# A change to a kernel

A Trainium2 kernel in raw Bass. Each change is traced through the code before it is run; then its result is given, and at the end why.

## The inputs

From the reference program:

~~~python
D_MODEL = 1024
BATCH = 1
SEQ = 512
DEPTH = 1
DEC_BATCH = 8
DEC_SEQ = 4
PAST_LEN = 2048
PAGE_SIZE = 128
HEAD_DIM = 64
H_SB = 8
H_DIL = 8
D_SB = H_SB * HEAD_DIM
D_DIL = H_DIL * HEAD_DIM
DIL_CONFIGS = ((128, 1), (512, 4), (2048, 16))
DIL_SPAN = 128
WIN_MAX = 2048
Q_BLOCK = 128
ROPE_THETA = 10000.0
SB_BIAS_INIT = -6.0
PEER_HEADS = 8
PEER_NKEYS = 128
PEER_N = PEER_NKEYS * PEER_NKEYS
PEER_DKEY = 256
PEER_TOPK = 16
PEER_TOKEN_BLOCK = 256
DN_ALPHA = (2.0 * DEPTH) ** 0.25
DN_BETA = (8.0 * DEPTH) ** -0.25
LN_EPS = 1e-5
kernel_name = 'hybrid_stickbreak_dilated_peer_step'
_drawn_inputs = setup_inputs
def setup_inputs(seed: int = 0) -> dict:
    key = jax.random.key(seed)
    ks = jax.random.split(key, 20)
    n_pages = PAST_LEN // PAGE_SIZE
    n_used = DEC_BATCH * n_pages
    n_pool = n_used + n_used // 4
    page_table = jax.random.permutation(ks[0], n_pool)[:n_used].reshape(DEC_BATCH, n_pages).astype(jnp.int32)
    n_buf = min(WIN_MAX, PAST_LEN)
    d_in = 3 * D_SB + 3 * D_DIL
    col_scale = jnp.concatenate([jnp.ones((2 * D_SB,)), jnp.full((D_SB,), DN_BETA),
                                 jnp.ones((2 * D_DIL,)), jnp.full((D_DIL,), DN_BETA)])
    w_in = jax.random.normal(ks[1], (D_MODEL, d_in), jnp.float32) * (D_MODEL ** -0.5) * col_scale[None, :]
    w_out = jax.random.normal(ks[2], (D_SB + D_DIL, D_MODEL), jnp.float32) * ((D_SB + D_DIL) ** -0.5) * DN_BETA
    return {
        'x_prompt': jax.random.normal(ks[3], (BATCH, SEQ, D_MODEL), jnp.float32),
        'x_sample': jax.random.normal(ks[4], (DEC_BATCH, DEC_SEQ, D_MODEL), jnp.float32),
        'cache_k_sb': jax.random.normal(ks[5], (n_pool, PAGE_SIZE, H_SB, HEAD_DIM), jnp.float32),
        'cache_v_sb': jax.random.normal(ks[6], (n_pool, PAGE_SIZE, H_SB, HEAD_DIM), jnp.float32) * DN_BETA,
        'page_table': page_table,
        'state_k_win': jax.random.normal(ks[7], (DEC_BATCH, n_buf, H_DIL, HEAD_DIM), jnp.float32),
        'state_v_win': jax.random.normal(ks[8], (DEC_BATCH, n_buf, H_DIL, HEAD_DIM), jnp.float32) * DN_BETA,
        'w_in': w_in,
        'w_out': w_out,
        'sb_logit_bias': SB_BIAS_INIT + 0.1 * jax.random.normal(ks[17], (H_SB,), jnp.float32),
        'ln1_g': 1.0 + 0.02 * jax.random.normal(ks[9], (D_MODEL,), jnp.float32),
        'ln1_b': 0.02 * jax.random.normal(ks[10], (D_MODEL,), jnp.float32),
        'peer_wq': jax.random.normal(ks[11], (D_MODEL, PEER_HEADS * PEER_DKEY), jnp.float32) * (D_MODEL ** -0.5),
        'peer_subkeys': jax.random.normal(ks[12], (2, PEER_NKEYS, PEER_DKEY // 2), jnp.float32) * ((PEER_DKEY // 2) ** -0.5),
        'peer_u': jax.random.normal(ks[13], (PEER_N, D_MODEL), jnp.float32) * (D_MODEL ** -0.5),
        'peer_v': jax.random.normal(ks[14], (PEER_N, D_MODEL), jnp.float32) * DN_BETA,
        'ln2_g': 1.0 + 0.02 * jax.random.normal(ks[15], (D_MODEL,), jnp.float32),
        'ln2_b': 0.02 * jax.random.normal(ks[16], (D_MODEL,), jnp.float32),
    }
def setup_inputs(seed=0):
    import zlib
    import numpy as np
    out = dict(_drawn_inputs(seed))
    spreads = {}
    factors = {'sb_logit_bias': 8.0, 'ln2_g': 2.86, 'ln2_b': 2.857}
    for name, (base, spread) in spreads.items():
        noise = np.random.default_rng([zlib.crc32(name.encode()), seed]).standard_normal(out[name].shape)
        drawn = base * np.exp(spread * noise) if base else spread * noise
        out[name] = jnp.asarray(drawn.astype(out[name].dtype))
    for name, factor in factors.items():
        out[name] = (out[name] * factor).astype(out[name].dtype)
    return out
~~~

## The kernel

This version passes the check below. Parts that the changes do not touch are left out, as marked.

~~~python
from contextlib import ExitStack
import numpy as np
import concourse.bass as bass
from concourse import mybir
F32 = mybir.dt.float32
F32R = mybir.dt.float32r
I32 = mybir.dt.int32
U32 = mybir.dt.uint32
ALU = mybir.AluOpType
ACT = mybir.ActivationFunctionType
AX_X = mybir.AxisListType.X
P = 128
# ... lines 13 to 15 left out
DB, DT = 8, 4
NS = DB * DT
# ... lines 18 to 20 left out
H, HD = 8, 64
DH = H * HD
NPAIR = H // 2
# ... lines 24 to 37 left out
SCALE = HD ** -0.5
# ... lines 39 to 41 left out
LOWEST = -3.0e38
# ... lines 43 to 45 left out
SET = 4
# ... lines 47 to 49 left out
NEAR = 4
FAR = 3
NW = NEAR + FAR
# ... lines 53 to 105 left out
class Steps:
    def __init__(self, eng, sem):
        self.eng, self.sem, self.base, self.n = eng, sem, 0, 0
    def do(self, ins):
        ins.then_inc(self.sem, 1)
        self.n += 1
    def wait(self, back=0):
        self.eng.wait_ge(self.sem, self.base + (self.n - back))
    def link(self, ins):
        self.do(ins)
        self.wait()
# ... lines 117 to 119 left out
    def leave(self, turns):
        assert self.n - self.start == self.per_turn, (self.n - self.start, self.per_turn)
        self.base, self.n = 0, self.start + turns * self.per_turn
def build(nc, x_prompt, x_sample, cache_k_sb, cache_v_sb, page_table, state_k_win, state_v_win,
# ... lines 124 to 127 left out
    with ExitStack() as ctx:
# ... lines 129 to 142 left out
        def sem(name):
            name = AGAIN.get(name, name)
            if name not in made:
                made[name] = ctx.enter_context(nc.semaphore(name))
            return made[name]
# ... lines 148 to 150 left out
        def open_era(name, cols):
            era.close()
# ... lines 153 to 164 left out
        def bank(b, n=1):
            return psum[:, b * BANK:(b + n) * BANK]
# ... lines 167 to 177 left out
        k_s = {k: take(NPAIR * NS).rearrange("p (c s) -> p c s", c=NPAIR) for k in ("sb", "dil")}
        q_wide = take(NPAIR * DB * NS).rearrange("p (c b n) -> p c b n", c=NPAIR, b=DB)
# ... lines 180 to 184 left out
        k_t = {k: take(NPAIR * N).rearrange("p (c n) -> p c n", c=NPAIR) for k in ("sb", "dil")}
# ... lines 186 to 188 left out
        def end_stage(eng):
            name = eng.engine
            stage[name] = stage.get(name, 0) + 1
            eng.drain().then_inc(over, 1)
            eng.wait_ge(over, 5 * stage[name])
# ... lines 194 to 197 left out
        def await_cleared(eng):
            eng.wait_ge(sem("cleared"), 1)
# ... lines 200 to 203 left out
        def own_steps(eng, name):
            if name not in steps:
                steps[name] = Steps(eng, sem(f"{name}_step"))
# ... lines 207 to 246 left out
        def _(pool):
            def rows_out(tile, prompt, sample, name, ready, value):
# ... lines 249 to 252 left out
                else:
                    for b in range(DB):
# ... lines 255 to 257 left out
            pages = "b t p h d -> p (b t) (h d)"
            rows_out(staged[1], k_sb_prompt.rearrange(pages), k_sb_sample.rearrange("b t h d -> (b t) (h d)"),
# ... lines 260 to 262 left out
            rows_out(v_n["sb"], v_sb_prompt.rearrange(pages), v_sb_sample.rearrange("b t h d -> (b t) (h d)"),
# ... lines 264 to 267 left out
            pool.wait_ge(sem("k_dil_out"), (1 + DB) * 16)
        @part("pe")
        def _(pe):
# ... lines 271 to 284 left out
            def turn(c, tiles):
                if c < 2:
                    pe.wait_ge(sem("proj_copied"), 10 * c + 10)
                else:
                    pe.wait_ge(sem("roped"), c - 1)
                for t in tiles:
                    v = 5 * c + t
                    if v >= 4:
                        pe.wait_ge(sem("qk_copied_dve"), v - 3)
                        if (v - 4) // 5 % 2 == 0:
                            pe.wait_ge(sem("q_copied_act"), 5 * ((v - 4) // 10) + (v - 4) % 5 + 1)
                    r = rows_of(t)
                    for pair in range(NPAIR):
                        last = pe.transpose(bank(4 + v % 4)[:, pair * P:pair * P + r],
                                            staged[c % 2][0:r, t, pair * P:(pair + 1) * P], ident[0:r, 0:r])
                    last.then_inc(sem("qk_ready"), 1)
# ... lines 301 to 320 left out
        def _(act):
            for t in range(NT):
                r = rows_of(t)
                for half in range(2):
                    u = 2 * t + half
                    act.wait_ge(sem("x_t_ready"), u + 1)
                    act.activation(x_r[:, 0, 4 * half:4 * half + 4, t * P:t * P + r],
                                   bank(u % 4).rearrange("p (k n) -> p k n", k=4)[:, :, 0:r], ACT.Copy)\
                        .then_inc(sem("x_high"), 1)
            act.wait_ge(sem("staged_cleared"), 7)
            def w_high(g):
                if g < NG_IN:
                    for e in range(2):
# ... lines 334 to 336 left out
                        act.activation(w_in_r[g % 2][:, 0, 4 * e:4 * e + 4, :], w_sb[e], ACT.Copy).then_inc(sem("w_high"), 1)
            def q_copy(c):
                kind = GROUPS[c].split("_")[1]
                for t in range(NT):
# ... lines 341 to 343 left out
                    src = bank(4 + v % 4).rearrange("p (c n) -> p c n", c=NPAIR)[0:64, :, 0:r]
                    act.activation(q_z[kind].rearrange("p (c e) n -> p c e n", e=2)[0:64, :, 0, t * P:t * P + r],
                                   src, ACT.Copy).then_inc(sem("q_copied_act"), 1)
            w_high(0)
            w_high(1)
            for c in range(len(GROUPS)):
# ... lines 350 to 355 left out
                for g in (2 * c, 2 * c + 1):
                    for t in range(NT):
                        u = NT * g + t
                        act.wait_ge(sem("proj_ready"), u + 1)
                        act.activation(proj_out(c, g % 2, t), bank(u % 4)[0:rows_of(t), 0:WC], ACT.Copy)\
# ... lines 361 to 365 left out
        def _(dve):
# ... lines 367 to 374 left out
            def qk_copy(c):
                kind = GROUPS[c].split("_")[1]
                for t in range(NT):
# ... lines 378 to 380 left out
                    src = bank(4 + v % 4).rearrange("p (c n) -> p c n", c=NPAIR)[:, :, 0:r]
# ... lines 382 to 387 left out
            def rope(c):
# ... lines 389 to 394 left out
                st.do(dve.tensor_tensor(ta, x1, cos, ALU.mult))
                st.link(dve.tensor_tensor(tb, x2, sin, ALU.mult))
                st.do(dve.tensor_tensor(rope_a, rope_a, rope_b, ALU.subtract))
                st.link(dve.tensor_tensor(x1, x1, sin, ALU.mult))
                st.link(dve.tensor_tensor(tb, x2, cos, ALU.mult))
                st.link(dve.tensor_tensor(x2, x1, tb, ALU.add))
# ... lines 401 to 429 left out
            st.link(dve.memset(q_wide, 0.0))
            dve.wait_ge(sem("sample_apart"), 4)
            for pair in range(NPAIR):
# ... lines 433 to 441 left out
        work_era.close()
# ... lines 443 to 460 left out
        def _(pool):
            pool.wait_ge(sem("v_sb_out"), 2 * 16)
            pool.wait_ge(sem("v_dil_out"), (1 + DB) * 16)
# ... lines 464 to 505 left out
        def _(act):
            st = own_steps(act, "act")
            def log_part(h):
# ... lines 509 to 512 left out
                st.link(act.activation(e, sb_z[h % 3], ACT.Abs))
                st.link(act.activation(e, e, ACT.Exp, scale=-1.0))
                act.activation(e, e, ACT.Ln, bias=1.0).then_inc(sem("sb_log"), 1)
            def out(h):
                act.wait_ge(sem("sb_out"), h + 1)
                act.activation(o_nat[:, :, h * HD:(h + 1) * HD],
                               bank(6 + h % 2)[:, 0:KB * HD].rearrange("p (t d) -> p t d", t=KB), ACT.Copy)\
                    .then_inc(sem("sb_out_copied"), 1)
            log_part(0)
            for h in range(H):
# ... lines 523 to 525 left out
                act.activation(sb_z[h % 3], sb_z[h % 3], ACT.Exp).then_inc(sem("sb_weights"), 1)
# ... lines 527 to 597 left out
        def _(act):
            def exps(h):
                act.wait_ge(sem("dl_neg"), h + 1)
                for qb in range(KB):
                    a = PT_AT[qb] * P
                    x = dl_p[h % 2][:, a:a + (qb + 1) * P]
                    act.activation(x, x, ACT.Exp, bias=dl_neg[h % 2][:, qb:qb + 1],
                                   accum_out=dl_sum[h % 2][:, qb:qb + 1]).then_inc(sem("dl_exp"), 1)
            exps(0)
            for h in range(H):
# ... lines 608 to 612 left out
                act.activation(dl_t[h % 2], bank(4, 3)[:, 0:WIDE], ACT.Copy).then_inc(sem("dl_turned"), 1)
        @part("dve")
        def _(dve):
            dve.wait_ge(sem("counts_in"), 2 * 16)
            def logits(h):
# ... lines 618 to 620 left out
                for qb in range(KB):
                    a, w = PT_AT[qb] * P, (qb + 1) * P
                    dve.tensor_tensor_reduce(out=dl_p[h % 2][:, a:a + w], in0=bank(qb)[:, 0:w], in1=counts[:, qb, 0:w],
                                             scale=SCALE, scalar=LOWEST, op0=ALU.add, op1=ALU.max,
# ... lines 625 to 627 left out
            def scale(h):
# ... lines 629 to 635 left out
            for h in range(H):
# ... lines 637 to 642 left out
                if h >= 1:
                    scale(h - 1)
            scale(H - 1)
# ... lines 646 to 658 left out
        def _(act):
            for u in range(8):
                t, half = u // 2, u % 2
                act.wait_ge(sem("o_t_ready"), u + 1)
                act.activation(o_t[:, 4 * half:4 * half + 4, t * P:(t + 1) * P],
                               bank(u % 4).rearrange("p (c n) -> p c n", c=4), ACT.Copy).then_inc(sem("o_t_copied"), 1)
        for engine in programs:
            programs[engine].append(end_stage)
# ... lines 667 to 674 stand in the diff
        take_in(work_era, "sample", ALL_COLUMNS - SAMPLE - SAMPLE_R - KD * D)
        parts_tensor = work_era.enter_context(nc.sbuf_tensor("sample_parts", [P, SAMPLE_R], F32R))
        at_r = [0]
        def take_s(cols):
# ... lines 679 to 682 left out
        ss_e = take(SW)
        ss_p, ss_c = take(SW + HT), take(SW + HT)
        ss_z = take(SW + HT)
        new_z, new_e, new_p = (take(DB * HT) for _ in range(3))
        mask_sb = take(DB * HT)
        k_turned = [take(DH).rearrange("p (c n) -> p c n", c=NPAIR) for _ in range(2)]
        pv_rows = take(DH)
        PV_N = 2 * HT + 8
        pv_cols = take(NPAIR * PV_N)
        v_parts = [take_s(2 * DH).rearrange("p (x c) -> p x c", x=2) for _ in range(V_PARTS)]
        v_new_r = take_s(2 * DH).rearrange("p (x c) -> p x c", x=2)
        vw = take(NW * DH).rearrange("p (m c) -> p m c", m=NW)
        q_b = take(NPAIR * HT).rearrange("p (c n) -> p c n", c=NPAIR)
        dw_p = take(WK + NS)
        dw_t = take((NW + 1) * HT).rearrange("p (m n) -> p m n", m=NW + 1)
        dw_rows = take(DH)
        window_sb = take(WK)
        fresh_sb = take(DB * NS)
        dw_max, dw_top, dw_sum, dw_inv = (small[0:HT, 128 + 4 * i:129 + 4 * i] for i in range(4))
        dw_max2 = small[0:HT, 129:130]
        wo_tensor = work_era.enter_context(nc.sbuf_tensor("w_out_sb", [P, KD * D], F32))
        wo_sb = wo_tensor[:, :].rearrange("p (k n) -> p k n", k=KD)
        kw = wo_tensor[:, 0:NW * DH].rearrange("p (m c) -> p m c", m=NW)
        kw_t = wo_tensor[:, NW * DH:2 * NW * DH].rearrange("p (c n) -> p c n", c=NPAIR)
        near_rows = [a.rearrange("b (m p) h d -> b p m (h d)", p=P) for a in (state_k_win, state_v_win)]
        far_rows = [a.rearrange("b (m g s) h d -> b m g s (h d)", g=32, s=16) for a in (state_k_win, state_v_win)]
        w_r = take_s(2 * (SW + HT)).rearrange("p (j x n) -> p j x n", j=PAGES + 1, x=2)
        z_pages = ss_z.rearrange("p (j n) -> p j n", j=PAGES + 1)
        cache_k = cache_k_sb.rearrange("g p h d -> g p (h d)")
        cache_v = cache_v_sb.rearrange("g p h d -> g p (h d)")
        def by_b(a):
# ... lines 714 to 731 stand in the diff
                for m in range(FAR):
                    sp.dma_start(to[:, NEAR + m, :], far_rows[x][bass.ds(b, 1), m, :, 0:DT, :]
                                 .rearrange("o g s c -> (o g) s c")).then_inc(sem(name), 16)
            def window_keys(b):
                sp.wait_ge(sem("kw_turned"), b + 1)
                window(b, 0, kw, "kw_in")
            def window_values(b):
                sp.wait_ge(sem("dw_out"), b + 1)
                window(b, 1, vw, "vw_in")
# ... lines 741 to 750 left out
            def turn(b, pages, before):
                for s in range(PAGES):
                    if s < PAGES - K_SLOTS and pages:
                        keys(b, K_SLOTS + s)
                    if s >= PAGES - K_SLOTS and pages and not (isinstance(b, int) and b == DB - 1):
                        keys(b + 1, s - (PAGES - K_SLOTS))
                    if before:
                        for j in range(V_SLOTS) if s == 0 else values_at(s + 1):
# ... lines 759 to 778 stand in the diff
            turn(DB - 1, True, True)
            turn(DB, False, True)
        @part("pe")
        def _(pe):
# ... lines 783 to 786 left out
            pe.drain().then_inc(sem("kw_turned"), 1)
            pe.drain().then_inc(sem("dw_out"), 1)
            pe.drain().then_inc(sem("dw_scores"), 1)
            out = by_b(bank(6)[0:NS, 0:DB * HT])
            for pair in range(NPAIR):
# ... lines 792 to 797 left out
            pe.matmul(bank(7)[:, 0:DB * HT], lhsT=tri, rhs=new_p, start=True, stop=True).then_inc(sem("new_sums"), 1)
            def turn_page(b, j):
                pe.wait_ge(sem(f"k_page_{j % K_SLOTS}"), 32 * b + 16 * (j // K_SLOTS) + 16)
                pe.wait_ge(sem("page_copied"), PAGES * b + j + 1)
                for pair in range(NPAIR):
# ... lines 803 to 805 left out
            def score(b, j):
                if j == 0:
                    pe.wait_ge(sem("seq_logits"), 2 * b + 1)
                pe.wait_ge(sem("page_copied"), PAGES * b + j + 3)
                for pair in range(NPAIR):
                    c = j * HT + pair * 8
                    last = pe.matmul(bank(2)[:, c:c + 8].rearrange("p (e t) -> p e t", e=2), lhsT=k_turned[j % 2][:, pair, :],
# ... lines 813 to 819 stand in the diff
            def weigh(b, j):
                if j == 0:
                    pe.wait_ge(sem("weights_low"), b + 1)
                    pe.wait_ge(sem("seq_rows"), b + 1)
# ... lines 824 to 828 left out
                for x in range(2):
                    last = pe.matmul(bank(5)[0:2 * HT, :], lhsT=w_r[:, j].rearrange("p x n -> p (x n)"), rhs=v[:, x, :],
                                     start=(j == 0 and x == 0), stop=(j == PAGES and x == 1))
                last.then_inc(sem("values_used" if j < PAGES else "seq_out"), 1)
# ... lines 833 to 838 stand in the diff
            def turn_keys(b, m):
                if m == 0:
                    pe.wait_ge(sem("kw_in"), 64 * b + 64)
                    pe.wait_ge(sem("dw_rows"), b + 1)
                else:
                    pe.wait_ge(sem(f"kw_copied_{(m - 1) % 2}"), (4 - (m - 1) % 2) * b + (m - 1) // 2 + 1)
                for pair in range(NPAIR):
                    last = pe.transpose(bank(3)[:, pair * P:(pair + 1) * P], kw[:, m, pair * P:(pair + 1) * P], ident)
                last.then_inc(sem("kw_turned" if m == NW - 1 else "kw_turn"), 1)
            def window_scores(b, ranges):
                if ranges[0][0] == 0:
                    pe.wait_ge(sem("kw_copied_0"), 4 * b + 4)
                    pe.wait_ge(sem("kw_copied_1"), 3 * b + 3)
                    pe.wait_ge(sem("q_b_ready"), b + 1)
                    pe.wait_ge(sem("dw_turned"), b + 1)
                for a, w in ranges:
                    for pair in range(NPAIR):
                        rhs = kw_t[:, pair, a:a + w] if a < WK else k_s["dil"][:, pair, :]
                        last = pe.matmul(bank(6, 2)[0:HT, a:a + w], lhsT=q_b[:, pair, :], rhs=rhs,
                                         start=(pair == 0), stop=(pair == NPAIR - 1))
                if ranges[-1][0] == WK:
                    last.then_inc(sem("dw_scores"), 1)
            def turn_weights(b):
                pe.wait_ge(sem("dw_scaled"), b + 1)
                for m in range(NW + 1):
                    w = P if m < NW else NS
                    last = pe.transpose(bank(6, 2)[0:w, m * P:(m + 1) * P], dw_p[:, m * P:m * P + w], ident)
                last.then_inc(sem("dw_turn"), 1)
            def weigh_window(b, ms):
# ... lines 868 to 870 left out
                for m in ms:
                    v = vw[:, m, :] if m < NW else v_n["dil"][:, 4, :]
                    last = pe.matmul(bank(3)[0:HT, :], lhsT=dw_t[:, m, :], rhs=v, start=(m == 0), stop=(m == NW))
                if ms[-1] == NW:
# ... lines 875 to 903 stand in the diff
                        for j in values_at(s):
                            weigh(b - 1, j)
                if before:
                    weigh(b - 1, PAGES)
                if pages:
                    score(b, PAGES - 1)
                if before:
                    turn_out(b - 1)
            over_sequences(pe, turn)
        @part("pool")
        def _(pool):
            with pool.Fori(0, DB) as b:
                pool.wait_ge(sem("dw_scores"), b + 1)
# ... lines 917 to 919 left out
        def _(act):
            st = own_steps(act, "act")
            act.drain().then_inc(sem("page_copied"), 2)
            act.activation(v_new_r[:, 0, :], v_n["sb"][:, 4, :], ACT.Copy).then_inc(sem("new_v_high"), 1)
            act.wait_ge(sem("new_logits"), 1)
            st.link(act.activation(new_e[0:NS], new_z[0:NS], ACT.Abs))
            st.link(act.activation(new_e[0:NS], new_e[0:NS], ACT.Exp, scale=-1.0))
# ... lines 927 to 932 stand in the diff
                        act.wait_ge(sem("page_scored"), PAGES * b + s + 1)
# ... lines 934 to 961 stand in the diff
                        st.do(act.activation(ss_z[:, 0:SW], ss_z[:, 0:SW], ACT.Exp))
                        act.wait_ge(sem("seq_out"), b)
                        st.wait()
                        act.activation(w_r[:, :, 0, :], z_pages, ACT.Copy)\
                            .then_inc(sem("weights_high"), 1)
                    for j in values_at(s + 1):
                        act.wait_ge(sem("values_used"), PAGES * (b - 1) + j + 1)
                        act.wait_ge(sem(f"v_page_{j % V_SLOTS}"), 16 * PAGES // V_SLOTS * (b - 1) + 16 * (j // V_SLOTS) + 16)
                        act.activation(v_parts[j % V_PARTS][:, 0], v_page[j % V_SLOTS], ACT.Copy).then_inc(sem("page_v_high"), 1)
            over_sequences(act, turn, st, 3)
        @part("dve")
        def _(dve):
            st = own_steps(dve, "dve")
            st.link(dve.tensor_copy(bias_ht, bias.rearrange("p (h o) -> p h o", o=1).to_broadcast([P, H, DT])))
            st.do(dve.memset(new_z, 0.0))
            st.do(dve.memset(new_p, 0.0))
            flat_bias = small[:, 8:40]
            st.do(dve.memset(dw_p, 0.0))
            st.do(dve.memset(dw_rows, 0.0))
            st.do(dve.memset(dw_t, 0.0))
            turned = bank(6, 2).rearrange("p (m n) -> p m n", m=NW + 1)
            dve.wait_ge(sem("masks_in"), 3 * 16)
            st.wait()
            st.link(dve.tensor_tensor(by_b(mask_sb)[0:NS], by_b(mask_sb)[0:NS],
                                      flat_bias[0:NS].rearrange("p (o n) -> p o n", o=1).to_broadcast([NS, DB, HT]), ALU.add))
            st.do(dve.memset(pv_rows, 0.0))
# ... lines 988 to 990 left out
            dve.scalar_tensor_tensor(new_z[0:NS], bank(6)[0:NS, 0:DB * HT], SCALE, mask_sb[0:NS], ALU.mult, ALU.add)\
# ... lines 992 to 996 left out
            dve.tensor_tensor(new_z[0:NS], new_z[0:NS], bank(7)[0:NS, 0:DB * HT], ALU.subtract)\
# ... lines 998 to 1002 left out
            dve.drain().then_inc(sem("seq_stored"), 1)
            dve.drain().then_inc(sem("dw_turned"), 1)
            dve.drain().then_inc(sem("dw_stored"), 1)
            dve.drain().then_inc(sem("dw_rows"), 1)
            def window_logits(b):
                dve.wait_ge(sem("dw_scores"), b + 2)
                st.do(dve.tensor_tensor(dw_p[0:HT, WK:WK + NS], bank(6, 2)[0:HT, WK:WK + NS],
                                        fresh_sb[0:HT, bass.ds(b * NS, NS)], ALU.add))
                dve.tensor_tensor_reduce(out=dw_p[0:HT, 0:WK], in0=bank(6, 2)[0:HT, 0:WK], in1=window_sb[0:HT],
                                         scale=SCALE, scalar=LOWEST, op0=ALU.add, op1=ALU.max, accum_out=dw_max)\
                    .then_inc(sem("dw_logits"), 1)
                st.wait()
                dve.tensor_scalar(dw_p[0:HT, WK:WK + NS], dw_p[0:HT, WK:WK + NS], SCALE, None, ALU.mult)\
                    .then_inc(sem("dw_logits"), 1)
                dve.wait_ge(sem("dw_logits"), 2 * b + 2)
                st.link(dve.tensor_reduce(dw_max2, dw_p[0:HT, WK:WK + NS], AX_X, ALU.max))
                st.link(dve.tensor_tensor(dw_top, dw_max, dw_max2, ALU.max))
                dve.tensor_scalar(dw_top, dw_top, -1.0, None, ALU.mult).then_inc(sem("dw_top"), 1)
            def normalise(b):
                dve.wait_ge(sem("dw_exp"), b + 1)
                dve.reciprocal(dw_inv, dw_sum).then_inc(sem("dw_inverse"), 1)
                dve.wait_ge(sem("dw_inverse"), b + 1)
                dve.tensor_scalar(dw_p[0:HT], dw_p[0:HT], dw_inv, None, ALU.mult).then_inc(sem("dw_scaled"), 1)
            def copy_turned(b):
                dve.wait_ge(sem("dw_turn"), b + 1)
                dve.tensor_copy(dw_t[:, 0:NW, :], turned[:, 0:NW, 0:HT])
                dve.tensor_copy(dw_t[0:NS, NW, :], turned[0:NS, NW, 0:HT]).then_inc(sem("dw_turned"), 1)
            def window_rows(b):
                dve.wait_ge(sem("dw_out"), b + 2)
                dve.tensor_copy(dw_rows[0:HT], bank(3)[0:HT, :]).then_inc(sem("dw_rows"), 1)
            def window_store(b):
                dve.wait_ge(sem("dw_rows_turned"), b + 1)
                out = bank(4, 2)[:, 0:NPAIR * (P + 8)].rearrange("p (c n) -> p c n", c=NPAIR)
                for e in range(2):
                    r = slice(64 * e, 64 * e + 64)
                    dve.tensor_scalar(o_t[r, 4:8, bass.ds(b * DT + SEQ, DT)], out[r, :, e * DT:(e + 1) * DT],
                                      1.0, None, ALU.mult).then_inc(sem("dw_stored"), 1)
            def logits(b):
                dve.wait_ge(sem("page_scored"), PAGES * b + PAGES + 2)
                dve.scalar_tensor_tensor(ss_z[:, 0:SW].rearrange("p (j n) -> p j n", j=PAGES),
                                         bank(2).rearrange("p (j n) -> p j n", j=PAGES), SCALE,
                                         flat_bias.rearrange("p (o n) -> p o n", o=1).to_broadcast([P, PAGES, HT]),
# ... lines 1045 to 1068 stand in the diff
                        st.link(dve.tensor_scalar(ss_p[:, SW:SW + HT], by_b(new_p)[:, bass.ds(b - 1, 1), :]
                                                  .rearrange("p o n -> p (o n)"), 1.0, None, ALU.mult))
                        st.do(dve.tensor_copy(ss_c[:, SW:SW + HT], ss_p[:, SW:SW + HT]))
                        st.link(dve.tensor_tensor(ss_c[:, 0:SW], ss_p[:, 0:SW], ss_p[:, HT:SW + HT], ALU.add))
                        for step in (2, 4, 8, 16):
                            w = SW + HT - step * HT
                            ins = dve.tensor_tensor(ss_c[:, 0:w], ss_c[:, 0:w], ss_c[:, step * HT:SW + HT], ALU.add)
                            if step < 16:
                                st.link(ins)
                            else:
                                ins.then_inc(sem("seq_suffix"), 1)
                    if s == SUMS_AT:
                        dve.wait_ge(sem("seq_sums"), b)
                        dve.tensor_tensor(ss_z[:, 0:SW], ss_z[:, 0:SW], bank(4), ALU.subtract).then_inc(sem("seq_exponents"), 1)
                    if s == EXP_AT:
                        dve.wait_ge(sem("weights_high"), b)
                        dve.tensor_tensor(w_r[:, :, 1, :], z_pages, w_r[:, :, 0, :], ALU.subtract)\
                            .then_inc(sem("weights_low"), 1)
                    for j in values_at(s + 1):
# ... lines 1088 to 1099 stand in the diff
                    st.link(dve.tensor_copy(pv_cols[:, 0:NPAIR * 2 * HT].rearrange("p (c n) -> p c n", c=NPAIR),
                                            bank(4).rearrange("p (c n) -> p c n", c=NPAIR)[:, :, 0:2 * HT]))
                    for e in range(2):
                        r = slice(64 * e, 64 * e + 64)
                        dve.tensor_tensor(o_t[r, 0:4, bass.ds((b - 1) * DT + SEQ, DT)], cols[r, :, e * DT:(e + 1) * DT],
                                          cols[r, :, HT + e * DT:HT + (e + 1) * DT], ALU.add).then_inc(sem("seq_stored"), 1)
# ... lines 1106 to 1109 left out
        work_era.close()
        era.close()
# ... lines 1112 to 1121 left out
        def layer_norm(dve, st, x, g, b, count, r=P):
            for half in range(2):
                st.do(dve.bn_stats(stats[0:r, half, :], x[:, half * 512:(half + 1) * 512]))
            st.wait()
            dve.bn_aggr(mean_var[0:r], stats[0:r]).then_inc(sem("variance"), 1)
            dve.wait_ge(sem("variance"), count)
            st.do(dve.scalar_tensor_tensor(x, x, mean_var[0:r, 0:1], g[0:r], ALU.subtract, ALU.mult))
            dve.wait_ge(sem("deviation"), count)
            st.link(dve.reciprocal(inverse[0:r], deviation[0:r]))
# ... lines 1131 to 1141 left out
            def turn(t):
                pe.wait_ge(sem("normed"), t + 1)
                for half in range(2):
                    u = 2 * t + half
                    if u >= 4:
                        pe.wait_ge(sem("h1_low"), u - 3)
                    for k in range(4):
                        last = pe.transpose(bank(4 + u % 4)[:, k * P:(k + 1) * P],
                                            x_nat[:, t, (4 * half + k) * P:(4 * half + k + 1) * P], ident)
                    last.then_inc(sem("h1_t_ready"), 1)
# ... lines 1152 to 1163 left out
        def _(act):
            act.wait_ge(sem("eps_set"), 1)
            for t in range(NT):
                act.wait_ge(sem("variance"), t + 1)
                act.activation(deviation, mean_var[:, 1:2], ACT.Sqrt, bias=eps).then_inc(sem("deviation"), 1)
                for half in range(2):
                    u = 2 * t + half
                    act.wait_ge(sem("h1_t_ready"), u + 1)
                    act.activation(h1_r[:, 0, 4 * half:4 * half + 4, t * P:(t + 1) * P],
                                   bank(4 + u % 4).rearrange("p (k n) -> p k n", k=4), ACT.Copy).then_inc(sem("h1_high"), 1)
# ... lines 1174 to 1214 left out
        def top16(dve, st, values, rest, out, index, n, chunk=None):
            for c in range(n):
                st.do(dve.max(out[:, c, 0:8], values[:, c, :]))
            for c in range(n):
                st.wait(n - 1)
                st.do(dve.max_index(index[:, c, 0:8], out[:, c, 0:8], values[:, c, :]))
            for c in range(n):
                st.wait(n - 1)
                st.do(dve.match_replace(rest[:, c, :], out[:, c, 0:8], values[:, c, :], LOWEST))
            for c in range(n):
                st.wait(n - 1)
                st.do(dve.max(out[:, c, 8:16], rest[:, c, :]))
            for c in range(n):
                st.wait(n - 1)
# ... lines 1229 to 1231 left out
                else:
                    st.do(ins)
            if chunk is not None:
                dve.wait_ge(sem("top_found"), chunk + 1)
            else:
                st.wait()
# ... lines 1238 to 1276 left out
        def _(act):
            def high(g):
# ... lines 1279 to 1281 left out
                act.activation(wq_r[g % 2][:, 0], wq_sb[g % 2], ACT.Copy).then_inc(sem("w_high"), 1)
            def scores_out(c):
# ... lines 1284 to 1286 left out
                act.activation(s_copy[c % 2], bank(4 + 2 * (c % 2), 2)[:, 0:NT * P].rearrange("p (t n) -> p t n", t=NT), ACT.Copy)\
# ... lines 1288 to 1290 left out
            for c in range(NC):
                for half in range(2):
# ... lines 1293 to 1296 left out
                    act.activation(pq[c % 2][:, half * 320:(half + 1) * 320], bank(u % 4)[:, 0:320], ACT.Copy)\
# ... lines 1298 to 1344 left out
        def times_index(eng, t, e):
            x = equal[e].rearrange("p (h k a) -> p h k a", h=PH, k=TK)
            index = top_f[:, t, :, e, :].rearrange("p h (o a) -> p h o a", o=1).to_broadcast([P, PH, TK, TK])
            return eng.tensor_tensor(x, x, index, ALU.mult)
        def top_k(dve, st, t, turn):
            grid = [PH, TK, TK]
            halves = top[:, t].rearrange("p (h e) k -> p h e k", e=2)
            st.link(dve.tensor_tensor(cand.rearrange("p h (a b) -> p h a b", a=TK),
# ... lines 1353 to 1359 left out
            st.do(dve.tensor_scalar(digit_u[0], flat_i, 4, None, ALU.logical_shift_right))
            st.link(dve.tensor_scalar(digit_u[1], flat_i, 15, None, ALU.bitwise_and))
            for e in range(2):
                st.do(dve.tensor_copy(digit_f[e], digit_u[e]))
            st.wait()
# ... lines 1365 to 1368 left out
            for e in range(2):
                ins = dve.tensor_tensor(equal[e].rearrange("p (n a) -> p n a", a=TK),
# ... lines 1371 to 1373 left out
                st.do(ins)
            for e in range(2):
                st.wait(1)
                st.do(times_index(dve, t, e))
            for e in range(2):
                st.wait(1)
                st.do(dve.tensor_reduce(ijg[:, e, :], equal[e].rearrange("p (n a) -> p n a", a=TK), AX_X, ALU.add))
            dve.wait_ge(sem("gate_exp"), turn + 1)
            st.link(dve.tensor_reduce(best_sum, gate_e.rearrange("p (h k) -> p h k", h=PH), AX_X, ALU.add))
            st.link(dve.reciprocal(best_inv, best_sum))
# ... lines 1384 to 1388 left out
        wq_era.close()
# ... lines 1390 to 1394 left out
        def over_chunks(eng, t, body):
            with eng.Fori(0, TILE_CHUNKS // 2) as i:
# ... lines 1397 to 1424 left out
        def _(pool):
            for b in range(DB):
# ... lines 1427 to 1466 left out
            def turn(t):
                pe.wait_ge(sem("ijg_ready"), t + 3)
                if t >= 2:
                    pe.wait_ge(sem("table_copied"), 4 * (TILE_CHUNKS * (t - 1) + 1))
                for x in range(3):
                    last = pe.transpose(bank(0)[:, x * P:(x + 1) * P], ijg[:, x, :], ident)
                last.then_inc(sem("ijg_turn"), 1)
# ... lines 1474 to 1490 left out
        def _(act):
# ... lines 1492 to 1494 left out
            def copy(c, s, i):
                act.wait_ge(sem(f"table_out_{s}"), 16 * i + 16)
                for q in range(4):
                    act.wait_ge(sem("table_ready"), 4 * c + q + 5)
                    act.activation(table[s][:, :, 8 * q:8 * q + 8].rearrange("p i n -> p n i"),
                                   bank(2 * q, 2).rearrange("p (n i) -> p n i", n=8), ACT.Copy).then_inc(sem("table_copied"), 1)
            for turn in range(2):
                act.wait_ge(sem("best_less"), turn + 1)
                act.activation(gate_e, gate_e, ACT.Exp).then_inc(sem("gate_exp"), 1)
            for t in range(NTD + 1):
                if t < NTD:
                    act.wait_ge(sem("best_less"), t + 3)
                    act.activation(gate_e, gate_e, ACT.Exp).then_inc(sem("gate_exp"), 1)
                    act.wait_ge(sem("ijg_turn"), t + 1)
                    act.activation(ijg_t[:, :, t * P:(t + 1) * P], bank(0)[:, 0:3 * P].rearrange("p (x n) -> p x n", x=3), ACT.Copy)\
# ... lines 1510 to 1514 left out
        wq_era.close()
        era.close()
        open_era("experts", ALL_COLUMNS - KEPT - H1_R - EXPERT_R)
        expert_r = era.enter_context(nc.sbuf_tensor("expert_parts", [P, EXPERT_R], F32R))
        ctx.callback(era.close)
# ... lines 1520 to 1533 left out
        def over_turns(eng, body):
            body(0)
            with eng.Fori(0, SETS // 2 - 2) as i:
                body(i + 1)
            body(SETS // 2 - 1)
        def is_last(turn, k):
            return isinstance(turn, int) and turn == SETS // 2 - 1 and k == 2 * SET - 1
        @part("sp")
        def _(sp):
# ... lines 1543 to 1546 left out
            def load(turn):
                for k in range(2 * SET):
                    x = 2 * SET * turn + k
                    if not (isinstance(turn, int) and turn == 0 and k < 2):
# ... lines 1551 to 1558 left out
                    if k == SET + 2 and not (isinstance(turn, int) and turn == SETS // 2 - 1):
# ... lines 1560 to 1581 left out
        def _(pe):
# ... lines 1583 to 1614 left out
            def blocks(turn):
                for k in range(2 * SET):
# ... lines 1617 to 1622 left out
                    if not (isinstance(turn, int) and turn == 0 and k == 0):
                        add_up(x - 1, 1 - s, first=isinstance(turn, int) and turn == 0 and k == 1)
# ... lines 1625 to 1627 left out
        def _(act):
            act.drain().then_inc(sem("gelu_done"), 2)
            def u_high(x, s, half):
# ... lines 1631 to 1633 left out
                act.activation(u_t[s][:, 0, 4 * half:4 * half + 4, :], bank(7).rearrange("p (k j) -> p k j", k=4), ACT.Copy)\
                    .then_inc(sem("u_high"), 1)
            def v_high(x, s, loads):
                act.wait_ge(sem("y_ready"), x + 1)
                act.wait_ge(sem(f"v_in_{s}"), 16 * loads + 16)
                act.activation(v_r[s][:, 0, :], v_sb[s], ACT.Copy).then_inc(sem("v_high"), 1)
# ... lines 1640 to 1643 left out
            def weight_high(x, s):
                act.wait_ge(sem("gated"), x + 2 * SET + 1)
                act.activation(weight[s][:, 0, :], gelu[s], ACT.Copy).then_inc(sem("weight_high"), 1)
# ... lines 1647 to 1667 left out
        def _(dve):
# ... lines 1669 to 1718 left out
            def blocks(turn):
                for k in range(2 * SET):
                    x = 2 * SET * turn + k
                    s, q, r = k % 2, 2 * turn + k // SET, k % SET
                    before = not (isinstance(turn, int) and turn == 0 and k < SET)
# ... lines 1724 to 1776 left out
        def _(sp):
            sp.wait_ge(sem("y_out"), NT * 16)
            sp.wait_ge(sem("window_moved"), 2 * DB * 16)
# ... lines 1780 to 1819 left out
~~~

## The check

Each version is built for the chip and then run in the instruction-level simulator with its race detector on. The run must end, and the outputs must be finite and agree with the reference within bounds. A version can fail by a data race, a semaphore race, a deadlock, NaN or inf, wrong values, a read of memory that it has not written, or a refusal by the build. The simulator fills memory that was never written with NaN and refuses most reads of bytes that still belong to an earlier tile.

## Change 1, to the kernel above

~~~diff
--- before.py
+++ after.py
@@ -667,8 +667,9 @@
             programs[engine].append(clear_semaphores if engine == "sp" else await_cleared)
         HT = H * DT
         SW = PAGES * HT
-        SUMS_AT, EXP_AT, PV_AT = 6, 7, 8
-        TOP_AT, EXP_W_AT, TURN_W_AT, OUT_W_AT = 9, 10, 12, 13
+        SUMS_AT, EXP_AT, PV_AT = 3, 4, 8
+        TOP_AT, EXP_W_AT, NORM_AT, TURN_W_AT, OUT_W_AT = 2, 3, 4, 5, 6
+        KEYS_AT, ROWS_AT, STORE_AT = 9, 10, 11
         WK = NW * P
         V_SLOTS, V_PARTS = 4, 4
         work_era.close()
@@ -714,18 +715,23 @@
             return a.rearrange("p (b n) -> p b n", b=DB)
         def over_sequences(eng, turn, st=None, per_turn=0):
             turn(0, True, False)
-            with eng.Fori(0, DB - 1) as i:
+            with eng.Fori(0, DB - 2) as i:
                 if st:
                     st.enter(i, per_turn)
                 turn(i + 1, True, True)
                 if st:
-                    st.leave(DB - 1)
+                    st.leave(DB - 2)
+            turn(DB - 1, True, True)
             turn(DB, False, True)
+        def more(b):
+            return not (isinstance(b, int) and b >= DB - 1)
         def values_at(step):
             return range(2 * (step - PV_AT), 2 * (step - PV_AT) + 2) if PV_AT <= step < PAGES else ()
         @part("sp")
         def _(sp):
             sp.dma_start(mask_sb[0:NS, :], mask_new).then_inc(sem("masks_in"), 16)
+            sp.dma_start(window_sb[0:HT, :], count_window).then_inc(sem("masks_in"), 16)
+            sp.dma_start(fresh_sb[0:HT, :], count_fresh).then_inc(sem("masks_in"), 16)
             def window(b, x, to, name):
                 sp.dma_start(to[:, 0:NEAR, :], near_rows[x][bass.ds(b, 1), :, WIN // P - NEAR:WIN // P, :]
                              .rearrange("o p m c -> (o p) m c")).then_inc(sem(name), 16)
@@ -759,20 +765,19 @@
                             v = j if s == 0 else j + V_SLOTS
                             if v < PAGES:
                                 values(b - 1, v)
-                    if s == 2 and pages:
-                        window_values(b)
-                    if s == NW + 1 and pages and not (isinstance(b, int) and b == DB - 1):
+                    if s == 1 and more(b):
                         window_keys(b + 1)
+                    if s == ROWS_AT and more(b):
+                        window_values(b + 1)
                     if s == TOP_AT and isinstance(b, int) and b == DB - 1:
                         sp.wait_ge(sem("dw_scores"), DB + 1)
                         for k in range(KD):
                             sp.dma_start(wo_sb[:, k, :], w_out[k * P:(k + 1) * P, :]).then_inc(sem("w_out_in"), 16)
             sp.wait_ge(sem("pages_in"), 16)
+            window_keys(0)
             for j in range(K_SLOTS):
                 keys(0, j)
-            window_keys(0)
-            sp.dma_start(window_sb[0:HT, :], count_window).then_inc(sem("masks_in"), 16)
-            sp.dma_start(fresh_sb[0:HT, :], count_fresh).then_inc(sem("masks_in"), 16)
+            window_values(0)
             turn(0, True, False)
             with sp.Fori(0, DB - 2) as i:
                 turn(i + 1, True, True)
@@ -813,7 +818,7 @@
                                      rhs=q_s["sb"][:, 2 * pair:2 * pair + 2, bass.ds(b * DT, DT)], start=True, stop=True)
                 last.then_inc(sem("page_scored"), 1)
             def sums(b):
-                pe.wait_ge(sem("dw_stored"), 2 * b + 3)
+                pe.wait_ge(sem("seq_stored"), 2 * b + 1)
                 pe.wait_ge(sem("seq_suffix"), b + 1)
                 pe.matmul(bank(4), lhsT=tri, rhs=ss_p[:, 0:SW], start=True, stop=False)
                 pe.matmul(bank(4), lhsT=ones, rhs=ss_c[:, HT:SW + HT], start=False, stop=True).then_inc(sem("seq_sums"), 1)
@@ -833,6 +838,7 @@
             def turn_out(b):
                 pe.wait_ge(sem("seq_rows"), b + 2)
                 pe.wait_ge(sem("seq_stored"), 2 * b + 1)
+                pe.wait_ge(sem("dw_stored"), 2 * min(b + 2, DB) + 1 if isinstance(b, int) else 2 * b + 5)
                 for pair in range(NPAIR):
                     last = pe.transpose(bank(4)[:, pair * P:(pair + 1) * P], pv_rows[:, pair * P:(pair + 1) * P], ident)
                 last.then_inc(sem("seq_turned"), 1)
@@ -875,29 +881,31 @@
                     last.then_inc(sem("dw_out"), 1)
             def turn_rows(b):
                 pe.wait_ge(sem("dw_rows"), b + 2)
-                pe.wait_ge(sem("seq_stored"), 2 * b + 1)
+                if not (isinstance(b, int) and b == 0):
+                    pe.wait_ge(sem("seq_exponents"), b)
                 for pair in range(NPAIR):
                     last = pe.transpose(bank(4)[:, pair * P:(pair + 1) * P], dw_rows[:, pair * P:(pair + 1) * P], ident)
                 last.then_inc(sem("dw_rows_turned"), 1)
+            for m in range(NW):
+                turn_keys(0, m)
             def turn(b, pages, before):
                 for s in range(PAGES):
                     if pages:
                         turn_page(b, s)
                         if s >= 1:
                             score(b, s - 1)
-                    if before and s == 0:
-                        turn_rows(b - 1)
-                    if pages:
-                        if s < NW:
-                            turn_keys(b, s)
-                        if s == NW:
+                        if s == 0:
                             window_scores(b, ((0, BANK),))
-                        if s == NW + 1:
+                        if s == 1:
                             window_scores(b, ((BANK, WK - BANK), (WK, NS)))
                         if s == TURN_W_AT:
                             turn_weights(b)
-                        if s >= OUT_W_AT:
+                        if OUT_W_AT <= s < OUT_W_AT + 3:
                             weigh_window(b, ((0, 1, 2), (3, 4, 5), (6, 7))[s - OUT_W_AT])
+                        if s == ROWS_AT:
+                            turn_rows(b)
+                        if s >= KEYS_AT and more(b):
+                            turn_keys(b + 1, s - KEYS_AT)
                     if before:
                         if s == SUMS_AT:
                             sums(b - 1)
@@ -927,6 +935,17 @@
             act.activation(new_e[0:NS], new_e[0:NS], ACT.Ln, bias=1.0).then_inc(sem("new_log"), 1)
             act.wait_ge(sem("new_exponents"), 1)
             act.activation(new_z[0:NS], new_z[0:NS], ACT.Exp).then_inc(sem("new_weights"), 1)
+            def key_copy(b, m):
+                if m == 0:
+                    act.wait_ge(sem("dw_scores"), b + 1)
+                if m < NW - 1:
+                    act.wait_ge(sem("kw_turn"), (NW - 1) * b + m + 1)
+                else:
+                    act.wait_ge(sem("kw_turned"), b + 2)
+                act.activation(kw_t[:, :, m * P:(m + 1) * P], bank(3).rearrange("p (c n) -> p c n", c=NPAIR), ACT.Copy)\
+                    .then_inc(sem("kw_copied_0"), 1)
+            for m in range(0, NW, 2):
+                key_copy(0, m)
             def turn(b, pages, before):
                 for s in range(PAGES):
                     if pages:
@@ -934,28 +953,17 @@
                         act.wait_ge(sem("page_turned"), PAGES * b + s + 1 + K_SLOTS)
                         act.activation(k_turned[s % 2], bank(s % 2).rearrange("p (c n) -> p c n", c=NPAIR), ACT.Copy)\
                             .then_inc(sem("page_copied"), 1)
-                        if s < NW and s % 2 == 0:
-                            if s == 0:
-                                act.wait_ge(sem("dw_scores"), b + 1)
-                            if s < NW - 1:
-                                act.wait_ge(sem("kw_turn"), (NW - 1) * b + s + 1)
-                            else:
-                                act.wait_ge(sem("kw_turned"), b + 2)
-                            act.activation(kw_t[:, :, s * P:(s + 1) * P], bank(3).rearrange("p (c n) -> p c n", c=NPAIR), ACT.Copy)\
-                                .then_inc(sem("kw_copied_0"), 1)
                         if s == EXP_W_AT:
                             act.wait_ge(sem("dw_top"), b + 1)
                             act.activation(dw_p[0:HT], dw_p[0:HT], ACT.Exp, bias=dw_top, accum_out=dw_sum).then_inc(sem("dw_exp"), 1)
+                        if s >= KEYS_AT and (s - KEYS_AT) % 2 == 0 and more(b):
+                            key_copy(b + 1, s - KEYS_AT)
                     if not before:
                         continue
                     if s == 0:
                         act.wait_ge(sem("seq_logits"), 2 * b + 1)
-                        st.do(act.activation(ss_e, ss_z[:, 0:SW], ACT.Abs))
-                    if s == 1:
-                        st.wait()
-                        st.do(act.activation(ss_e, ss_e, ACT.Exp, scale=-1.0))
-                    if s == 2:
-                        st.wait()
+                        st.link(act.activation(ss_e, ss_z[:, 0:SW], ACT.Abs))
+                        st.link(act.activation(ss_e, ss_e, ACT.Exp, scale=-1.0))
                         act.activation(ss_e, ss_e, ACT.Ln, bias=1.0).then_inc(sem("seq_log"), 1)
                     if s == EXP_AT:
                         act.wait_ge(sem("seq_exponents"), b)
@@ -1045,24 +1053,37 @@
                                          ALU.mult, ALU.add).then_inc(sem("seq_logits"), 1)
                 dve.tensor_scalar(ss_z[:, SW:SW + HT], by_b(new_z)[:, bass.ds(b, 1), :].rearrange("p o n -> p (o n)"),
                                   1.0, None, ALU.mult).then_inc(sem("seq_logits"), 1)
+            def key_copy(b, m):
+                dve.wait_ge(sem("kw_turn"), (NW - 1) * b + m + 1)
+                dve.tensor_copy(kw_t[:, :, m * P:(m + 1) * P], bank(3).rearrange("p (c n) -> p c n", c=NPAIR))\
+                    .then_inc(sem("kw_copied_1"), 1)
+            for m in range(1, NW, 2):
+                key_copy(0, m)
+            def window_step(b, s):
+                if s == TOP_AT:
+                    window_logits(b)
+                if s == NORM_AT:
+                    normalise(b)
+                if s == TURN_W_AT:
+                    copy_turned(b)
+                if s == KEYS_AT:
+                    window_rows(b)
+                if s == STORE_AT:
+                    window_store(b)
+                if s > KEYS_AT and (s - KEYS_AT) % 2 == 1 and more(b):
+                    key_copy(b + 1, s - KEYS_AT)
             def turn(b, pages, before):
                 for s in range(PAGES):
-                    if before and s == 1:
-                        window_store(b - 1)
-                    if pages:
-                        if s < NW and s % 2 == 1:
-                            dve.wait_ge(sem("kw_turn"), (NW - 1) * b + s + 1)
-                            dve.tensor_copy(kw_t[:, :, s * P:(s + 1) * P], bank(3).rearrange("p (c n) -> p c n", c=NPAIR))\
-                                .then_inc(sem("kw_copied_1"), 1)
-                        if s == TOP_AT:
-                            window_logits(b)
-                        if s == TURN_W_AT - 1:
-                            normalise(b)
-                        if s == TURN_W_AT:
-                            copy_turned(b)
-                    if not before:
-                        continue
-                    if s == 3:
+                    if pages and s in (TOP_AT, NORM_AT):
+                        window_step(b, s)
+                    if before:
+                        page_step(b, s)
+                    if pages and s not in (TOP_AT, NORM_AT):
+                        window_step(b, s)
+                close(b, pages, before)
+            def page_step(b, s):
+                if True:
+                    if s == 0:
                         dve.wait_ge(sem("seq_log"), b)
                         dve.wait_ge(sem("seq_logits"), 2 * b + 1)
                         st.do(dve.scalar_tensor_tensor(ss_p[:, 0:SW], ss_z[:, 0:SW], 0.0, ss_e, ALU.max, ALU.add))
@@ -1088,12 +1109,12 @@
                         dve.wait_ge(sem("page_v_high"), PAGES * (b - 1) + j + 1)
                         dve.tensor_tensor(v_parts[j % V_PARTS][:, 1], v_page[j % V_SLOTS], v_parts[j % V_PARTS][:, 0], ALU.subtract)\
                             .then_inc(sem("page_v_low"), 1)
+            def close(b, pages, before):
                 if before:
                     dve.wait_ge(sem("seq_out"), b + 1)
                     dve.tensor_copy(pv_rows[0:2 * HT], bank(5)[0:2 * HT, :]).then_inc(sem("seq_rows"), 1)
                 if pages:
                     logits(b)
-                    window_rows(b)
                 if before:
                     dve.wait_ge(sem("seq_turned"), b)
                     cols = pv_cols.rearrange("p (c n) -> p c n", c=NPAIR)
~~~

### Trace

1. Diff in order.
 - Constants: SUMS_AT 3, EXP_AT 4, TOP_AT 2, EXP_W_AT 3, NORM_AT 4, TURN_W_AT 5, OUT_W_AT 6, KEYS_AT 9, ROWS_AT 10, STORE_AT 11. PV_AT stays 8.
 - `over_sequences`: turn 0, a loop over turns 1..6, then turn 7 and turn 8; `more(b)` is added.
 - SP: the mask loads are moved; `window_keys(b+1)` goes to s=1, `window_values(b+1)` to s=10, and sequence 0 is loaded ahead (`kw`, `vw`, `kw_in`, `vw_in`).
 - PE: `sums` waits on `seq_stored`; `turn_out` waits on `dw_stored`; `turn_rows` waits on `seq_exponents` (bank 4). `turn_keys(b+1, s-9)` is at s=9..15, with sequence 0 before the turns (bank 3); window scores are at s=0,1 (banks 6, 7).
 - ACT: `key_copy` at s=9, 11, 13, 15 with `kw_copied_0`; the log chain is gathered at s=0.
 - DVE: `key_copy` at s=10, 12, 14 with `kw_copied_1`; `window_step` and `page_step` are split; `window_rows` moves from the end of the turn to s=9, `window_store` to s=11.

2. Mask loads. `masks_in` gets three DMAs of 16, and DVE waits for `3 * 16`. Only the full sum passes, so all three have landed. Closed.

3. Keys of sequence 0. `window_keys(0)` waits `kw_turned` 1, met by the PE drain. PE `turn_keys(0, 0)` waits `kw_in` 64 and `dw_rows` 1, the latter met by the DVE drain. ACT `key_copy(0, 0)` waits `dw_scores` 1 and `kw_turn` 1. For m=1 PE waits `kw_copied_0` at 4*0+0+1 = 1; for m=2 it waits `kw_copied_1` at 1, which DVE `key_copy(0, 1)` gives. For m=6 it waits `kw_copied_1` 3; ACT then waits `kw_turned` 2. The totals 4 and 3 are what `window_scores(0)` needs. Each read of bank 3 precedes the next write.

4. Can turn 0 finish its window? PE s=0 and s=1 score, raising `dw_scores` to 2. DVE s=2 `window_logits(0)` waits 2 and raises `dw_top`. ACT s=3 raises `dw_exp` to 1; DVE s=4 raises `dw_scaled`. PE s=5 turns the weights and DVE s=5 copies them. PE s=6, 7, 8 weighs (0,1,2), (3,4,5), (6,7), so `dw_out` is 1+1 = 2. DVE s=9 `window_rows(0)` waits `dw_out` 0+2 and raises `dw_rows` to 2. This fits PE's `turn_keys(1, 0)` at s=9, which needs `dw_rows` 2. In turn 0 `before` is false, so DVE runs no `page_step`. Turn 0 flows.

5. Rest of turn 0. PE s=11 `turn_rows(0)` waits `dw_rows` 2, skips the exponent wait, and writes bank 4; DVE s=11 `window_store(0)` waits `dw_rows_turned` 1. PE's `turn_keys(1, 2)` at s=11 waits `kw_copied_1` at 3*1+0+1 = 4, from DVE `key_copy(1, 1)` at s=10, which stands ahead of the store. No loop there. The store reads columns 136*pair + 4*e, at most 416 wide, so bank 4 only.

6. Bank 4 between `window_store(0)` and `sums(0)` in turn 1, s=3. The removed wait on `dw_stored` would have ordered it directly. Now `pe.wait_ge(sem("seq_suffix"), b + 1)` needs a DVE instruction issued after the store, in turn 1 s=0. The Trainium skill says VectorE's queue is strict FIFO, and dependent DVE work with `st.link` waits lies between. That carries the order.

7. `kw` reload: SP s=1 of turn b waits `kw_turned` b+2, so all seven transposes of sequence b are over. The next key copies in `kw_t` wait `dw_scores` b+2, after `window_scores(b)`. The `wo_sb` load in turn 7 waits `dw_scores` 9, also after the last read of `kw_t`. Closed.

8. Turn 1, the first with both `pages` and `before`, at s=9. Does the early key work still fit around the value pages? The three streams in issue order:
 - ACT: `page_copied`, then `key_copy(2, 0)` since s - KEYS_AT = 0 and `more(1)` holds. Only afterwards comes `for j in values_at(s + 1)`, with values_at(10) = 4, 5, raising `page_v_high`.
 - PE: `turn_page`, `score(1, 8)`, then `turn_keys(2, 0)`, before the weighing of pages 2 and 3.
 - DVE: s=9 is not in `(TOP_AT, NORM_AT)`, so `page_step(1, 9)` runs first, then `window_step(1, 9)` with `window_rows(1)`.

9. Values at that point. ACT `key_copy(2, 0)`: `dw_scores` 3 is met by `window_scores(1)`; `kw_turn` must reach 6*2+0+1 = 13. Sequences 0 and 1 gave 6 each (the seventh raises `kw_turned`), so 12 stands. Only PE `turn_keys(2, 0)` gives the 13th.
 PE `turn_keys(2, 0)`: needs `dw_rows` 2+1 = 3. The drain gave 1 and `window_rows(0)` gave 1, so 2 stands. Only DVE `window_rows(1)` gives the third.
 DVE before `window_rows(1)`: `page_step(1, 9)` waits `dve.wait_ge(sem("page_v_high"), PAGES * (b - 1) + j + 1)` with j=4, thus 5. ACT has copied values 0, 1 at s=7 and 2, 3 at s=8, so 4 stands. The fifth is issued by ACT after `key_copy(2, 0)`.
 The circle is ACT on `kw_turn`, PE on `dw_rows`, DVE on `page_v_high`, ACT.

10. Could an unseen increment break it? `kw_turn` is counted exactly by the waits that guard bank 3, and its passing use was PE's m = 0..5. `page_v_high` guards a subtraction that reads the part ACT has just written, so an extra count would leave the passing kernel racing. The `dw_rows` drain is printed once. None of the three streams can skip its wait, since each engine issues in order. Nor can DVE reach `window_rows(1)` earlier: the step split puts only TOP_AT and NORM_AT ahead of the page step.

11. Does turn 1 reach s=9? s=0: ACT raises `seq_log` and DVE raises `seq_suffix`. DVE s=2 runs `window_logits(1)`. PE s=3 sums; DVE subtracts at s=3 after `seq_sums`. ACT s=3 does the window exp, whose `dw_top` comes from DVE s=2. ACT s=4 gives `weights_high`, DVE s=4 normalises and then gives `weights_low`. PE s=8 weighs pages 0 and 1, whose parts were made at s=7. Nothing circular is seen earlier.

12. Later waits such as `turn_out`'s `2 * min(b + 2, DB) + 1` come only after s=9 of turn 1, so they do not decide. Operands and shapes of the moved instructions are unchanged. The forecast is a hang in the first looped turn, certain on every schedule because the cycle lies in per-engine program order. A race flagged in the prologue or around bank 4 is possible but less likely, as steps 3 and 6 show.

Verdict before the run: it deadlocks (chance of passing: 3 in 100).

### Result

The version deadlocked.

~~~text
DeadlockException: Deadlock detected!
simulate(): machine quiescent with 15 timeline(s) still parked — deadlock:
  Core 0: PE waits for DVE, DVE waits for ACT, ACT waits for PE.
  The program has branches, so an instruction said to be still to come may never run.
  Core 0: PE is stuck at I-5005 (Matmult, kernel.py:852): dl_neg (Sem111) is 2 and must be >= 3. DVE I-10761 (TensorCopy, kernel.py:1040) would add 1, but comes 3 instructions after I-10755, where DVE is stuck; 1 more instruction would add to it.
  Core 0: DVE is stuck at I-10755 (TensorTensor, kernel.py:1110): page_v_high (Sem230) is 4 and must be >= 5. ACT I-9073 (Activation, kernel.py:978) adds 1 on each pass of its loop, and ACT is stuck in that loop at I-9107; 47 more instructions would add to it.
  Core 0: ACT is stuck at I-9107 (Activation, k
~~~

## Trying a fix

Step 9 found this circle: PE's `dl_neg` count 2 against 3 is its `dw_rows` wait, DVE's is `page_v_high` 4 against 5, and ACT's cut line fits its `kw_turn` wait. `window_rows(b)` must precede `page_step(b, 9)`; that breaks the circle and keeps the schedule.

~~~diff
--- before.py
+++ after.py
@@ -1075,9 +1075,9 @@
             def turn(b, pages, before):
                 for s in range(PAGES):
-                    if pages and s in (TOP_AT, NORM_AT):
+                    if pages and s in (TOP_AT, NORM_AT, KEYS_AT):
                         window_step(b, s)
                     if before:
                         page_step(b, s)
-                    if pages and s not in (TOP_AT, NORM_AT):
+                    if pages and s not in (TOP_AT, NORM_AT, KEYS_AT):
                         window_step(b, s)
                 close(b, pages, before)
~~~

`window_rows(b)` waits only for `dw_out`, which PE raises at step 8, so `turn_keys`, `key_copy` and then the value copies can proceed. Later key copies on DVE feed a later PE step, so no similar circle appears. No semaphore count changes. The remaining risk is a race that the hang hid, chiefly on bank 4 between `window_store` and `sums`, or in left-out lines. Chance of passing: 77 in 100.

The patched version passed the check.

The patched version passed, which bears out the circle and shows no hidden race in this check; it was not run on a chip. The patch cures the fault: DVE now raises `dw_rows` before it waits for `page_v_high`, so PE's wait can be met. In exchange, the page subtractions of that step stand behind `window_rows`. Issuing ACT's value copies ahead of its `key_copy` would also break the circle by the code, but was not run. The `AGAIN` table that would map `dw_rows` to `dl_neg` is left out, but the message's lines agree with it: 852 is the transpose in `turn_keys`, and 1040 is the copy in `window_rows` that raises `dw_rows`.

## Why change 1 failed

The deciding rule comes from the code and the message: each stream stops at an unmet wait, and work behind it cannot be issued. Before the change, `window_rows(b)` closed the turn and the key copies stood at s=0 to 6, ahead of the first value copies at s=7. The debugging page of the Trainium skill lists unsatisfiable waits as a cause of hangs, so a chip would hang too (not run).

The trace in hindsight. The verdict before the run was right, and step 9 decided it.

Step 5 is false in "PE s=11 `turn_rows(0)`": `ROWS_AT` is 10, so PE turns the rows at s=10. The store at s=11 and the verdict are unaffected.

Step 10 leans partly on left-out lines for the absence of further increments; the stuck values confirm it. Step 12 left a race in the prologue or around bank 4 possible. The patched version keeps those lines and passed, which settles that doubt for the checker only.

To carry over. When a change moves work of several engines into the same step of a software pipeline, write out each engine's issue order inside that step and follow every wait to the instruction that meets it, in the first turn where both halves run as well as in turn 0.
